# A change to a kernel

A Trainium2 kernel in raw Bass. Each change is traced through the code before it is run; then its result is given, and at the end why.

## The inputs

From the reference program:

~~~python
D_MODEL = 2048
BATCH = 1
SEQ = 256
DEPTH = 1
CHUNK = 64
Q_BLOCK = 128
N_MIXERS = 3
RMS_EPS = 1e-6
SB_HEADS = 16
SB_HEAD_DIM = D_MODEL // SB_HEADS
HG_HEADS = 16
HG_KEY_DIM = D_MODEL // HG_HEADS
HG_VAL_DIM = D_MODEL // HG_HEADS
HG_WIDTH = HG_HEADS * HG_KEY_DIM
MLA_HEADS = 16
MLA_NOPE = 128
MLA_ROPE = 64
MLA_V = 128
MLA_Q_RANK = 768
MLA_KV_RANK = 512
ROPE_THETA = 10000.0
D_FF = 4 * D_MODEL
MIX_WIDTH = D_MODEL
POOL_WIDTH = MIX_WIDTH // 2
POOL_WINDOWS = (2, 4, 8, 16)
POOL_GROUPS = len(POOL_WINDOWS)
POOL_GROUP_DIM = POOL_WIDTH // POOL_GROUPS
NSA_HEADS = 16
NSA_HEAD_DIM = (MIX_WIDTH - POOL_WIDTH) // NSA_HEADS
NSA_KV_GROUPS = 4
NSA_Q_PER_KV = NSA_HEADS // NSA_KV_GROUPS
KV_WIDTH = NSA_KV_GROUPS * NSA_HEAD_DIM
N_BRANCH = 3
CMP_BLOCK = 32
CMP_STRIDE = 16
CMP_HIDDEN = 256
SEL_BLOCK = 64
N_SEL = 8
WINDOW = 512
FORCE_SCORE = 1e4
IN_SPLITS = (POOL_WIDTH, NSA_HEADS * NSA_HEAD_DIM) + (KV_WIDTH,) * 6 + (NSA_HEADS * N_BRANCH,)
REL_BUCKETS = 32
def setup_inputs(seed=0):
    out = dict(first_inputs(seed))
    for name, value in second_inputs(seed + 1).items():
        if name != "x":
            out[name + "_2"] = value
    return out
def setup_inputs(seed=0):
    import zlib
    import numpy as np
    out = dict(_drawn_inputs(seed))
    spreads = {}
    factors = {'mix_norm_w_2': 2.977,
     'q_norm_w_2': 8.0,
     'k_norm_w_2': 8.0,
     'cmp_k_pos_2': 5.661,
     'cmp_k_b1_2': 35.467,
     'cmp_v_b1_2': 64.0,
     'pool_scale_2': 8.637,
     'ffn_norm_w_2': 16.879,
     'ple_norm_w_2': 64.0,
     'rel_bias_2': 2.975,
     'cmp_v_pos_2': 8.0}
    for name, (base, spread) in spreads.items():
        noise = np.random.default_rng([zlib.crc32(name.encode()), seed]).standard_normal(out[name].shape)
        drawn = base * np.exp(spread * noise) if base else spread * noise
        out[name] = __import__('jax').numpy.asarray(drawn.astype(out[name].dtype))
    for name, factor in factors.items():
        out[name] = (out[name] * factor).astype(out[name].dtype)
    return out
~~~

## The kernel

This version passes the check below. Parts that the changes do not touch are left out, as marked.

~~~python
from contextlib import ExitStack
import numpy as np
import concourse.bass as bass
from concourse import mybir
P = 128
F32 = mybir.dt.float32
U32 = mybir.dt.uint32
ALU = mybir.AluOpType
ACT = mybir.ActivationFunctionType
AX_X = mybir.AxisListType.X
S = 256
D = 2048
MT = S // P
KC = D // P
# ... lines 15 to 20 left out
TRI_W = 384
# ... lines 22 to 28 left out
PH, NK, TOPK = 8, 128, 16
SLOTS = PH * TOPK
EG = 2
GROUPS = 4
J_QKV, J_WO, J_W1, J_W2, J_W1B, J_W2B, J_WIN = 0, 12, 16, 24, 32, 40, 48
J_CMP, J_WOUT, J_WQ, J_GATE = 56, 57, 61, 65
# ... lines 35 to 39 left out
X = {}
_n = 0
for _name, _count in _uses:
    X[_name] = _n
# ... lines 44 to 46 left out
def used(j, d=0):
    return 4 + 8 * (j + 1) + 8 * d
# ... lines 49 to 83 left out
def build(nc, a, out, line_dram):
    with ExitStack() as ctx:
        def sem(name):
            return ctx.enter_context(nc.semaphore(name))
        placed = [(nc.sbuf_base + 63) // 64 * 64]
        def place(name, cols, dt=F32, offset=None):
            at_ = placed[0] if offset is None else offset
# ... lines 91 to 98 left out
        vrows, _ = place("vrows", 16384, offset=raw_at)
# ... lines 100 to 103 left out
        best, _ = place("best", KC * S, offset=al_at)
        big, big_at = place("big", 16384)
# ... lines 106 to 117 left out
        rstd = place("rstd", MT)[0]
# ... lines 119 to 125 left out
        psc, b1c, posT = gT[:, 80:88], gT[:, 88:92], gT[:, 92:124]
        gates = place("gates", MT * WIN_REST)[0]
        nrm = place("nrm", 3 * 64)[0]
        idx = gbc[:, 0:MT * SLOTS].bitcast(U32)
        gts = gbc[:, MT * SLOTS:2 * MT * SLOTS]
        idxc = place("idxc", GROUPS * EG, U32)[0]
        hcur = place("hcur", GROUPS * EG)[0]
# ... lines 133 to 137 left out
        iota16 = cst[:, 4 * P + TRI_W:]
        def v3(t, o, x, y):
            return t[:, o:o + x * y].rearrange("p (x y) -> p x y", x=x)
# ... lines 141 to 184 left out
        qp = [v3(big, n * 1024, 4, S) for n in range(2)]
        scm = [[v3(big, 4096 + m * 1024 + j * 512, 4, P) for j in range(2)] for m in range(MT)]
        scm2 = [v3(big, 6144 + m * 512, 4, P) for m in range(MT)]
        scr = [[v3(eacc, 3072 + j * 512, 4, P) for j in range(2)],
               [v3(eacc, 1024 + j * 512, 4, P) for j in range(2)],
# ... lines 190 to 196 stand in the diff
        topf = v3(gbc, 1536, 8, TOPK)
        bv = v3(gbc, 1664, HH, TOPK)
        bp = v3(gbc, 1728, HH, TOPK).bitcast(U32)
        pq = v3(gbc, 1792, HH, TOPK).bitcast(U32)
        pf = gbc[:, 1856:1920]
        i1 = gbc[:, 1920:1984]
        i2 = gbc[:, 1984:2048]
# ... lines 204 to 211 stand in the diff
        Ahw = v3(eacc, 0, KC, S)
        Alw = v3(best, 0, KC, S)
        plew = (tm[:, 0, :].rearrange("p (k s) -> p k s", k=KC), Alw[:, :, P:S])
        pin = v3(gbc, 1536, MT, 256)
        pT = Ahw[:, 0:4, P:S]
# ... lines 217 to 223 left out
        split_done = sem("split_done")
        parts_used = sem("parts_used")
# ... lines 226 to 254 left out
        dve_link = sem("dve_link")
# ... lines 256 to 279 left out
        scm_moved = sem("scm_moved")
        best_shift = sem("best_shift")
        best_exp = sem("best_exp")
        idx_ready = sem("idx_ready")
        diag_ready = [sem(f"diag_ready{g}") for g in range(GROUPS)]
        idx_copied = sem("idx_copied")
        u_landed = [sem(f"u_landed{g}") for g in range(GROUPS)]
        v_landed = [sem(f"v_landed{g}") for g in range(GROUPS)]
        dots_done = [sem(f"dots_done{g}") for g in range(GROUPS)]
        gelu_done = [sem(f"gelu_done{g}") for g in range(GROUPS)]
        v_done = [sem(f"v_done{g}") for g in range(GROUPS)]
# ... lines 291 to 311 left out
        def wait_aux_evac(eng, k, more=0):
            eng.wait_ge(aux_evac[k % 4], k // 4 + 1 + more)
        def wait_acc_evac(eng, n, more=0):
            eng.wait_ge(acc_evac[n % 2], 2 * (n // 2) + 4 + more)
        block = ctx.enter_context(nc.Block())
        @block.sync
        def _(sp):
            def unit(j, q, dst, src, wait=True, d=0):
                if wait:
                    sp.wait_ge(split_done, 8 * j + 2 * q + 2 + d * 8)
# ... lines 322 to 363 left out
            sp.wait_ge(parts_used, used(J_WIN + 7))
# ... lines 365 to 376 left out
            sp.wait_ge(parts_used, used(J_WOUT))
# ... lines 378 to 380 left out
            per = SLOTS // (GROUPS * EG)
            sp.wait_ge(dots_done[GROUPS - 1], EG * per)
# ... lines 383 to 387 left out
            sp.wait_ge(u_landed[GROUPS - 1], 16 * EG * MT * per)
            for q in range(4):
                if q % 2 == 0:
                    sp.wait_ge(v_done[q // 2], MT * per * EG + EG)
# ... lines 392 to 401 left out
        def _(act):
            links = [0]
            def link(ins):
                links[0] += 1
                ins.then_inc(act_link, 1)
                act.wait_ge(act_link, links[0])
# ... lines 408 to 416 left out
            def squares(src, cols, sums, junk):
                for m in range(MT):
                    nc.scalar.activation(junk[m], src[:, m, cols], ACT.Square, accum_out=sums(m)).then_inc(sq_done, 1)
# ... lines 420 to 426 left out
            def conv(j, hq, d=0, width=512):
                act.wait_ge(w_landed[hq // 2], landed(j, hq // 2, d))
                act.wait_ge(parts_used, 8 * j + hq + 1 + d * 8)
                nc.scalar.copy(whv[hq % 4][:, :, 0:width], raw_half[hq][:, :, 0:width]).then_inc(hi_done, 1)
            def first(j, d=0, width=512):
                for hq in range(4):
                    conv(j, hq, d, width)
            def second(j, d=0, width=512, between=None, at=4):
                for hq in range(4, 8):
                    conv(j, hq, d, width)
                    if hq == at and between is not None:
                        between()
            def take_tile(name, gain, n):
                for c in range(4 * n, 4 * n + 4):
                    k = X[name] + c // 2
                    act.wait_ge(aux_done, k + 1)
                    nc.scalar.activation(Ah_v[:, c, :], aux(k)[:, (c % 2) * S:(c % 2 + 1) * S], ACT.Copy,
                                         scale=gT[:, 16 * gain + c:16 * gain + c + 1]).then_inc(a_hi, 1)
# ... lines 445 to 461 left out
            def weights_exp(g):
                wait_aux_evac(act, X["sb"] + 12 * g + 7)
                nc.scalar.activation(at, at, ACT.Exp).then_inc(at_ready, 1)
            def outputs_hi(g):
                for h in range(4):
                    k = X["sb"] + 12 * g + 8 + h
                    act.wait_ge(aux_done, k + 1)
                    nc.scalar.copy(O_[0][:, 4 * g + h, :], aux(k)[:, 0:S]).then_inc(o_hi, 1)
            def softplus_log(g):
# ... lines 471 to 473 left out
                nc.scalar.activation(ee, ee, ACT.Exp, scale=-1.0).then_inc(soft_ready, 1)
                act.wait_ge(soft_ready, 3 * g + 2)
                nc.scalar.activation(ee, ee, ACT.Ln, bias=1.0).then_inc(soft_ready, 1)
            def values_evac(g):
                va = A_QKV + 3 * g + 2
                act.wait_ge(parts_used, used(J_QKV + 3 * g + 2))
# ... lines 480 to 512 left out
            act.sem_inc(h_ready, 2)
            for half, (j1, j2, a1, a2) in enumerate(((J_W1, J_W2, A_W1, A_W2), (J_W1B, J_W2B, A_W1B, A_W2B))):
                for n in range(8):
                    second(j1 + n, between=(lambda: take_tile("norm1", 1, 3)) if half + n == 0 else None, at=5)
                    first(j1 + n + 1)
                    act.wait_ge(parts_used, used(j1 + n))
# ... lines 519 to 524 left out
                    nc.scalar.copy(hTh[:, n * 1024:n * 1024 + 1024], z).then_inc(h_hi, 1)
# ... lines 526 to 538 left out
            for n in range(8):
# ... lines 540 to 547 left out
                act.wait_ge(parts_used, used(J_WIN + n))
                ps = [banks[2 * (n % 2) + m] for m in range(MT)]
                for m in range(MT):
# ... lines 551 to 563 left out
                    else:
                        nc.scalar.activation(gates[:, m * WIN_REST:(m + 1) * WIN_REST], ps[m][:, 0:WIN_REST],
                                             ACT.Sigmoid, scale=rmix[:, m:m + 1]).then_inc(acc_evac[n % 2], 1)
# ... lines 567 to 570 left out
            for c in range(8):
                k = X["pool"] + c // 2
                act.wait_ge(aux_done, k + 1)
                nc.scalar.activation(Ah_v[:, c, :], aux(k)[:, (c % 2) * S:(c % 2 + 1) * S], ACT.Copy,
                                     scale=psc[:, c:c + 1]).then_inc(a_hi, 1)
# ... lines 576 to 585 left out
            nc.scalar.activation(cex3, csc3, ACT.Exp).then_inc(cmp_exp, 1)
            def wout_conv(w):
                conv(J_WOUT + w // 8, w % 8)
            def exps(u):
                g, q, r, gq = att_unit(u)
                act.wait_ge(s_ready, u + 1)
                for b in range(2):
                    sums = 8 + 8 * (gq % 2) + 4 * b + r
                    nrm_max = 2 * (u % 4) + b
                    nc.scalar.activation(sA[u % 4][:, b, 0:P * (q + 1)], sA[u % 4][:, b, 0:P * (q + 1)], ACT.Exp,
                                         scale=-1.0, bias=nrm[:, nrm_max:nrm_max + 1],
                                         accum_out=nrm[:, sums:sums + 1]).then_inc(e_ready, 1)
            def take_turned(u):
# ... lines 599 to 602 left out
                nc.scalar.copy(pA[u % 4][:, 0:n, :], banks[4 + turn_use(u) % 2][:, 0:n * P].rearrange(
                    "p (n s) -> p n s", n=n)).then_inc(p_ready, 1)
            def out_hi(g):
                act.wait_ge(turned, out_turn_use(g) + 1)
                nc.scalar.copy(Ah_v[:, 8 + 2 * g:10 + 2 * g, :], banks[4 + out_turn_use(g) % 2][:, :].rearrange(
# ... lines 608 to 610 left out
            for s in range(40):
                if s < 32:
                    exps(s)
                if s == 1:
                    act.wait_ge(co_done, 2)
                    for n in range(2):
                        nc.scalar.copy(ob[:, 0, n * 512:n * 512 + 512], banks[n][:, :]).then_inc(co_taken[0], 1)
# ... lines 618 to 624 left out
            act.dma_start(gbc[:, :], a["ffn_norm_w"].rearrange("(o d) -> o d", o=1).broadcast_to((P, D))
                          ).then_inc(gbc_landed, 16)
            for n in range(NT):
                for w in range(20 + 4 * n, 24 + 4 * n):
                    if w < 32:
                        wout_conv(w)
                    else:
                        conv(J_WQ, w - 32)
                    if w in (25, 29):
# ... lines 634 to 639 stand in the diff
                    act.wait_ge(aux_done, k + 1)
                    nc.scalar.copy(homes[m], aux(k)[:, :].rearrange("p (h k) -> p h k", h=4)).then_inc(aux_evac[k % 4], 1)
            for j in range(4):
                for hq in range(4, 8):
                    conv(J_WQ + j, hq)
                    if j == 0 and hq < 6:
                        take_tile("norm3", 3, hq - 2)
                    if j in (1, 2) and hq == 5:
# ... lines 648 to 653 stand in the diff
                    root(3)
                act.wait_ge(parts_used, used(J_WQ + j))
# ... lines 656 to 668 stand in the diff
                                     scale=rstd[:, m:m + 1]).then_inc(gelu_done[g], 1)
            def gate_hi(m, n, bank, turned_, hi_):
                act.wait_ge(turned_, n + 1)
                for c in range(4):
                    kc = 4 * n + c
                    nc.scalar.activation(Ah_v[:, kc, m * P:(m + 1) * P], bank[:, c * P:(c + 1) * P], ACT.Copy,
                                         scale=gT[:, 64 + kc:65 + kc]).then_inc(hi_, 1)
            def final_squares(m):
                for n in range(NT):
                    act.wait_ge(peer_added, 4 * m + n + 1)
                    nc.scalar.activation(junk[m][n], xf[m][:, n * 512:n * 512 + 512].rearrange("p (c s) -> p c s", c=4),
                                         ACT.Square, accum_out=ss[:, m * NT + n:m * NT + n + 1]).then_inc(sq_done, 1)
            def final_root(m):
                act.wait_ge(ms_ready, 5 + m)
                nc.scalar.activation(rt[:, m:m + 1], ms[:, m:m + 1], ACT.Sqrt).then_inc(rt_ready, 1)
            def take_projected(m):
                for n in range(NT):
                    act.wait_ge(pp_done, 4 + 4 * m if m else n + 1)
                    nc.scalar.copy(pp[m][:, n * 512:n * 512 + 512], banks[(n + 1) % 4][:, :]).then_inc(pp_taken, 1)
            per = SLOTS // (GROUPS * EG)
            best_weights(0)
            for i in range(per // 2):
# ... lines 691 to 698 stand in the diff
            for i in range(5):
                for g in range(GROUPS):
                    gelus(1, i, g)
                if i == 0:
                    final_squares(0)
                elif i == 1:
                    for n in range(NT):
                        gate_hi(0, n, banks[n], x0_turned, x0_hi)
                elif i == 2:
# ... lines 708 to 710 left out
            with act.Fori(5, per) as i:
                for g in range(GROUPS):
                    gelus(1, i, g)
            first(J_GATE)
# ... lines 715 to 718 left out
            for n in range(NT):
                second(J_GATE + n)
                if n < 3:
                    first(J_GATE + n + 1)
# ... lines 723 to 726 left out
                for m in range(MT):
                    if n == NT - 1 and m == 0:
                        act.wait_ge(last_first, 1)
                    else:
                        act.wait_ge(parts_used, used(J_GATE + n))
                    nc.scalar.activation(sg[n % 2][m], banks[2 * (n % 2) + m][:, :], ACT.Sigmoid, scale=r4[:, m:m + 1]
                                         ).then_inc(acc_evac[n % 2], 1)
        @block.vector
        def _(dve):
            links = [0]
            def link(ins):
                links[0] += 1
                ins.then_inc(dve_link, 1)
                dve.wait_ge(dve_link, links[0])
            V_ = nc.vector
            def rms(n, squares):
                dve.wait_ge(sq_done, squares)
                link(V_.tensor_reduce(ms[:, :], v3(ss, 0, MT, NT), AX_X, ALU.add))
                V_.tensor_scalar(ms[:, :], ms[:, :], 1.0 / D, EPS, ALU.mult, ALU.add).then_inc(ms_ready, 1)
                dve.wait_ge(rt_ready, n + 1)
                link(V_.reciprocal(rstd[:, :], rt[:, :]))
            def conv(j, hq, d=0, width=512):
                split_jobs = j - (j > J_CMP)
                dve.wait_ge(hi_done, 8 * split_jobs + hq + 1 + d * 8)
                V_.tensor_tensor(wlv[hq % 4][:, :, 0:width], raw_half[hq][:, :, 0:width], whf[hq % 4][:, :, 0:width],
                                 ALU.subtract).then_inc(split_done, 1)
            def first(j, d=0, width=512):
                for hq in range(4):
                    conv(j, hq, d, width)
            def second(j, d=0, width=512, between=None, at=4):
                for hq in range(4, 8):
                    conv(j, hq, d, width)
                    if hq == at and between is not None:
                        between()
            def take_tile(name, gain, h0, n):
                for c in range(4 * n, 4 * n + 4):
                    k = X[name] + c // 2
                    if c % 2 == 0:
                        dve.wait_ge(a_hi, h0 + c + 2)
# ... lines 766 to 770 left out
            def add_tile(end, a_index, n):
                dve.wait_ge(parts_used, end)
# ... lines 773 to 776 left out
            def add_scaled_tile(end, a_index, n, scale):
                dve.wait_ge(parts_used, end)
                cols = slice(n * 512, n * 512 + 512)
                for m in range(MT):
                    V_.scalar_tensor_tensor(xr[:, m, cols], banks[2 * (a_index % 2) + m][:, :], scale[:, m:m + 1],
                                            xr[:, m, cols], ALU.mult, ALU.add).then_inc(acc_evac[a_index % 2], 1)
            def add_to_scaled_tile(end, a_index, n, scale):
                dve.wait_ge(parts_used, end)
# ... lines 785 to 814 left out
            def take_outputs(g):
                for h in range(4):
                    k = X["sb"] + 12 * g + 8 + h
                    dve.wait_ge(o_hi, 4 * g + h + 1)
                    at_ = slice((4 * g + h) * S, (4 * g + h + 1) * S)
                    hi = slice(1024 + (4 * g + h) * S, 1024 + (4 * g + h + 1) * S)
                    V_.tensor_tensor(tmp_r[:, at_], aux(k)[:, 0:S], hTlf[:, hi], ALU.subtract).then_inc(aux_evac[k % 4], 1)
            def masked_logits(g):
                for h in range(4):
                    k = X["sb"] + 12 * g + h
                    dve.wait_ge(aux_done, k + 1)
                    V_.tensor_tensor(zm[:, h, :], aux(k)[:, 0:TRI_W], neg, ALU.add).then_inc(aux_evac[k % 4], 1)
            for g in range(SB_GROUPS):
# ... lines 828 to 838 left out
                dve.wait_ge(parts_used, used(jq))
                for b in range(2):
                    V_.scalar_tensor_tensor(qT[:, 2 * b:2 * b + 2, :], banks[2 * (qa % 2) + b][:, :].rearrange(
                        "p (h s) -> p h s", h=2), SB_SCALE, rows, ALU.mult, ALU.mult).then_inc(acc_evac[qa % 2], 1)
                second(jq + 1)
                first(jq + 2)
                dve.wait_ge(parts_used, used(jq + 1))
                for b in range(2):
                    V_.tensor_tensor(kT[:, 2 * b:2 * b + 2, :], banks[2 * (ka % 2) + b][:, :].rearrange(
                        "p (h s) -> p h s", h=2), rows, ALU.mult).then_inc(acc_evac[ka % 2], 1)
                second(jq + 2, between=lambda: masked_logits(g), at=5)
                dve.wait_ge(soft_ready, 3 * g + 3)
                V_.scalar_tensor_tensor(sp, zm, 0.0, ee, ALU.max, ALU.add).then_inc(sp_ready, 1)
# ... lines 852 to 861 left out
            for half, (j1, j2, a1, a2) in enumerate(((J_W1, J_W2, A_W1, A_W2), (J_W1B, J_W2B, A_W1B, A_W2B))):
                for n in range(8):
# ... lines 864 to 867 left out
                    V_.tensor_tensor(h, h, h, ALU.mult).then_inc(h_squared, 1)
# ... lines 869 to 875 left out
                    V_.tensor_tensor(hTl[:, cols], h, hThf[:, cols], ALU.subtract).then_inc(h_ready, 1)
                for n in range(NT):
# ... lines 878 to 883 left out
                    if half:
# ... lines 885 to 888 left out
                        for m in range(MT):
                            V_.tensor_tensor(xr[:, m, cols], xr[:, m, cols], gbc[:, cols], ALU.mult).then_inc(x2_ready, 1)
            def final_and_mix_norms():
                dve.wait_ge(sq_done, 30)
                link(V_.tensor_reduce(ms[:, :], v3(ss, 0, MT, NT), AX_X, ALU.add))
                V_.tensor_scalar(ms[:, :], ms[:, :], 1.0 / D, EPS, ALU.mult, ALU.add).then_inc(ms_ready, 1)
# ... lines 895 to 900 left out
                V_.tensor_scalar(ms[:, :], ms[:, :], 1.0 / D, EPS, ALU.mult, ALU.add).then_inc(ms_ready, 1)
                dve.wait_ge(rt_ready, 3)
                link(V_.reciprocal(rmix[:, :], rt[:, :]))
                V_.tensor_tensor(rmix[:, :], rmix[:, :], rfin[:, :], ALU.mult).then_inc(rmix_ready, 1)
# ... lines 905 to 934 left out
            V_.scalar_tensor_tensor(qn3, qn3, DK ** -0.5, qnw[:, :].unsqueeze(1).broadcast_to((P, 32, DK)),
                                    ALU.mult, ALU.mult).then_inc(qk_norm, 1)
# ... lines 937 to 982 left out
            V_.tensor_scalar(nrm[:, 48:49], nrm[:, 48:49], 1.0 / DK, EPS, ALU.mult, ALU.add).then_inc(head_ms, 1)
# ... lines 984 to 1038 left out
            def logits(u):
# ... lines 1040 to 1044 left out
                for b in range(2):
                    last = V_.tensor_tensor_reduce(
                        out=sA[u % 4][:, b, 0:w], in0=banks[6 + u % 2][:, b * S:b * S + w], in1=TB[:, 4 * g + r, S - w:S],
                        scale=-1.0, scalar=3e38, op0=ALU.add, op1=ALU.min,
                        accum_out=nrm[:, 2 * (u % 4) + b:2 * (u % 4) + b + 1])
# ... lines 1050 to 1068 left out
            def out_lo(g):
                dve.wait_ge(a_hi, H_MIX + 8 + 2 * g + 2)
                V_.tensor_tensor(Al_v[:, 8 + 2 * g:10 + 2 * g, :], banks[4 + out_turn_use(g) % 2][:, :].rearrange(
                    "p (c s) -> p c s", c=2), Ahf[:, 8 + 2 * g:10 + 2 * g, :], ALU.subtract).then_inc(o_split, 1)
            for s in range(40):
                if s and s % 8 == 0 and s <= 32:
                    n = s // 8 - 1
                    add_to_scaled_tile(used(J_WOUT - 1) + 4 * (n + 1), A_WOUT + 2 * n, n, rfin)
# ... lines 1077 to 1089 left out
            for n in range(NT):
                for w in range(20 + 4 * n, 24 + 4 * n):
                    if w < 32:
                        wout_conv(w)
                    else:
                        conv(J_WQ, w - 32)
                    if w in (25, 29):
                        take_tile("norm3", 3, H_NORM3, n - 1)
                add_tile(used(J_WOUT - 1) + 16 + 4 * (n + 1), A_WOUT + 8 + n, n)
            def best_keys(m, f0, src, work):
                fs = range(4)
                for f in fs:
                    last = V_.max(topv[m][:, f0 + f, 0:8], src[:, f, :])
                link(last)
                for f in fs:
                    V_.max_index(topi[m][:, f0 + f, 0:8], topv[m][:, f0 + f, 0:8], src[:, f, :])
                for f in fs:
                    last = V_.match_replace(work[:, f, :], topv[m][:, f0 + f, 0:8], src[:, f, :], -3e38)
                link(last)
                for f in fs:
                    last = V_.max(topv[m][:, f0 + f, 8:16], work[:, f, :])
                link(last)
# ... lines 1112 to 1166 stand in the diff
                    take_tile("norm3", 3, H_NORM3, hq - 2)
            for u in range(4):
                k = X["skt"] + u
                dve.wait_ge(aux_done, k + 1)
                V_.tensor_copy(skT[:, 4 * u:4 * u + 4, :], aux(k)[:, :].rearrange("p (n s) -> p n s", n=4)
                               ).then_inc(aux_evac[k % 4], 1)
            conv(J_WQ + 1, 0)
            conv(J_WQ + 1, 1)
            dve.wait_ge(sq_done, 40)
            dve.wait_ge(gbc_landed, 32)
            for m in range(MT):
                link(V_.tensor_tensor(xn[:, m, :], xr[:, m, :], gbc[:, :], ALU.mult))
                conv(J_WQ + 1, 2 + m)
            rms(3, 40)
# ... lines 1181 to 1234 stand in the diff
                                 gts[:, bass.ds(i * (GROUPS * EG) + (m * SLOTS + g * EG), EG)], ALU.mult
                                 ).then_inc(w_done, 1)
                dve.wait_ge(w_done, GROUPS * m * per + g + 1 + i * GROUPS)
                dve.wait_ge(v_done[g], EG * m * per + EG + i * EG)
                for b in range(EG):
                    V_.tensor_scalar(diag[m][g][b], ident, wcur[:, g * EG + b:g * EG + b + 1], None, ALU.mult
                                     ).then_inc(diag_ready[g], 1)
            def gate_lo(m, n, bank, hi_, lo_):
                dve.wait_ge(hi_, 4 * n + 4)
                for c in range(4):
                    kc = 4 * n + c
                    lo = V_.scalar_tensor_tensor(Al_v[:, kc, m * P:(m + 1) * P], bank[:, c * P:(c + 1) * P],
                                                 gT[:, 64 + kc:65 + kc], Ahf[:, kc, m * P:(m + 1) * P],
                                                 ALU.mult, ALU.subtract)
                lo.then_inc(lo_, 1)
            def sums_out(m):
                dve.wait_ge(v_done[GROUPS - 1], EG * (m + 1) * per + EG)
                for n in range(NT):
                    V_.tensor_copy(xf[m][:, n * 512:n * 512 + 512], banks[4 * m + n][:, :]).then_inc(peer_added, 1)
            def final_mean(m):
                dve.wait_ge(sq_done, 44 + 4 * m)
                link(V_.tensor_reduce(ms[:, m:m + 1], ss[:, m * NT:(m + 1) * NT], AX_X, ALU.add))
                V_.tensor_scalar(ms[:, m:m + 1], ms[:, m:m + 1], 1.0 / D, EPS, ALU.mult, ALU.add).then_inc(ms_ready, 1)
# ... lines 1258 to 1275 stand in the diff
                    dots(0, i, g)
                    weights(0, i, g)
            for i in range(5):
                for g in range(GROUPS):
                    dots(1, i, g)
                    weights(1, i, g)
                if i == 0:
                    sums_out(0)
                elif i == 1:
# ... lines 1285 to 1287 left out
                elif i == 2:
                    dve.wait_ge(p_turned, 1)
                    V_.tensor_copy(pT, banks[0][:, :].rearrange("p (n s) -> p n s", n=4)).then_inc(p_moved, 1)
                elif i == 3:
                    final_factor(0)
            with dve.Fori(5, per) as i:
                for g in range(GROUPS):
                    dots(1, i, g)
                    weights(1, i, g)
            conv(J_GATE, 0)
            conv(J_GATE, 1)
            sums_out(1)
            conv(J_GATE, 2)
            conv(J_GATE, 3)
# ... lines 1302 to 1306 left out
            for n in range(NT):
                second(J_GATE + n)
                if n < 3:
                    first(J_GATE + n + 1)
                for m in range(MT):
# ... lines 1312 to 1315 left out
                    V_.tensor_tensor(xf[m][:, cols], xf[m][:, cols], s, ALU.add).then_inc(out_ready, 1)
        @block.tensor
        def _(pe):
            def acc_free(n, more):
                pe.wait_ge(acc_evac[n % 2], 2 * (n // 2) + 2 + more)
            def rows_job(j, n, x=None, width=512, first=True, last=True, k0=0, jd=0, am=0,
# ... lines 1322 to 1325 left out
                for hq in range(8):
# ... lines 1327 to 1329 left out
                    pe.wait_ge(split_done, 8 * j + hq + 9 + jd * 8)
# ... lines 1331 to 1340 left out
                    mm.then_inc(parts_used, 1)
            def cols_job(j, n, jd=0, am=0, before=None):
                acc_free(n, am)
                xh, xl = A_
                for hq in range(8):
# ... lines 1346 to 1348 left out
                    pe.wait_ge(split_done, 8 * j + hq + 9 + jd * 8)
# ... lines 1350 to 1360 left out
                    mm.then_inc(parts_used, 1)
# ... lines 1362 to 1371 left out
            for pair in acc_evac:
                pe.sem_inc(pair, 2)
            pe.sem_inc(parts_used, 4)
# ... lines 1375 to 1455 left out
            def flips(piece):
                pe.wait_ge(xp_landed[piece % 2], 16 * (piece // 2 + 1))
# ... lines 1458 to 1535 left out
            pe.sem_inc(split_done, 8)
            pe.sem_inc(parts_used, 8)
# ... lines 1538 to 1626 left out
            def wout_part(w):
# ... lines 1628 to 1636 left out
                pe.wait_ge(split_done, 8 * j + hq + 9)
# ... lines 1638 to 1645 left out
                mm.then_inc(parts_used, 1)
# ... lines 1647 to 1663 left out
            pe.sem_inc(acc_evac[1], 8)
# ... lines 1665 to 1697 left out
            def sum_rows(m, i, last=False):
                for g in range(GROUPS):
                    pe.wait_ge(v_landed[g], 16 * EG * (m * per + 1) + i * (16 * EG))
                    for b in range(EG):
                        pe.wait_ge(diag_ready[g], EG * m * per + b + 1 + i * EG)
# ... lines 1703 to 1705 left out
                        mm.then_inc(v_done[g], 1)
            per = SLOTS // (GROUPS * EG)
            wait_aux_evac(pe, X["psc"] + 7)
# ... lines 1709 to 1765 left out
            for hq in range(4):
                pe.wait_ge(split_done, 8 * J_GATE + hq + 9)
                gate_part(0, hq, 0)
                turn_final(1, hq, banks[4 + hq], x1_turned)
            for hq in range(4):
                pe.wait_ge(x1_lo, hq // 2 + 1)
                gate_part(0, hq, 1).then_inc(parts_used, 1)
            for hq in range(4, 8):
                pe.wait_ge(split_done, 8 * J_GATE + hq + 9)
                pe.wait_ge(x1_lo, hq // 2 + 1)
                gate_part(0, hq, 0)
                gate_part(0, hq, 1).then_inc(parts_used, 1)
            for n in range(1, NT - 1):
                rows_job(J_GATE + n, A_GATE + n)
            n = NT - 1
            acc_free(A_GATE + n, 0)
            for hq in range(4):
                pe.wait_ge(split_done, 8 * (J_GATE + n) + hq + 9)
                gate_part(n, hq, 0)
                gate_part(n, hq, 1).then_inc(parts_used, 1)
            for hq in range(4, 8):
                pe.wait_ge(split_done, 8 * (J_GATE + n) + hq + 9)
                mm = gate_part(n, hq, 0)
            mm.then_inc(last_first, 1)
            for hq in range(4, 8):
                gate_part(n, hq, 1).then_inc(parts_used, 1)
        @block.gpsimd
        def _(pool):
            nc.gpsimd.memset(idxc[:, :], 0).then_inc(split_done, 8)
            pool.wait_ge(qk_norm, 2)
# ... lines 1796 to 1805 stand in the diff
                                      ).then_inc(idx_copied, 1)
                pool.wait_ge(idx_copied, 1)
                pool.sem_clear(idx_copied)
            def rows_u(g):
                for b in range(EG):
                    nc.gpsimd.indirect_dma_start(
                        out=ubuf[g][b], out_offset=None, in_=a["peer_u"],
                        in_offset=bass.IndirectOffsetOnAxis(ap=idxc[:, g * EG + b:g * EG + b + 1], axis=0),
                    ).then_inc(u_landed[g], 16)
            def rows_v(g):
                for b in range(EG):
                    nc.gpsimd.indirect_dma_start(
                        out=vbuf[g][b], out_offset=None, in_=a["peer_v"],
# ... lines 1819 to 1846 stand in the diff
            "mlp_w1": "mlp_w1", "mlp_w2": "mlp_w2", "p": "p_2", "mix_norm_w": "mix_norm_w_2", "w_in": "w_in_2",
            "q_norm_w": "q_norm_w_2", "k_norm_w": "k_norm_w_2", "cmp_k_pos": "cmp_k_pos_2", "cmp_k_w1": "cmp_k_w1_2",
            "cmp_k_b1": "cmp_k_b1_2", "cmp_k_w2": "cmp_k_w2_2", "cmp_v_pos": "cmp_v_pos_2", "cmp_v_w1": "cmp_v_w1_2",
            "cmp_v_b1": "cmp_v_b1_2", "cmp_v_w2": "cmp_v_w2_2", "pool_w": "pool_w_2", "pool_scale": "pool_scale_2",
            "w_out": "w_out_2", "ffn_norm_w": "ffn_norm_w_2", "peer_w_q": "peer_w_q_2",
# ... lines 1852 to 1875 left out
~~~

## The check

Each version is built for the chip and then run in the instruction-level simulator with its race detector on. The run must end, and the outputs must be finite and agree with the reference within bounds. A version can fail by a data race, a semaphore race, a deadlock, NaN or inf, wrong values, a read of memory that it has not written, or a refusal by the build. The simulator fills memory that was never written with NaN and refuses most reads of bytes that still belong to an earlier tile. The race detector takes semaphore waits and drains, with what follows from them, as order. Queue order serves between TensorE's matmuls and transposes, except in the row-tile case below; on another engine it does not order a compute instruction's write after an earlier compute instruction's read, whatever the distance. It also counts as data races, when nothing orders them, two engines on one PSUM bank and 32-partition quadrant, reads included; two matmuls from different row tiles of one tiling mode into one bank and quadrant; and two Pool instructions in which different Q7 cores both read or both write the same 16 partitions, the cores being counted from each operand's start partition. A wait on an engine's compute instruction covers its earlier compute instructions. Most reads of SBUF or PSUM bytes last written under another tensor's name are refused, padding included.

## Change 1, to the kernel above

~~~diff
--- before.py
+++ after.py
@@ -190,7 +190,9 @@
                [v3(eacc, 2048 + j * 512, 4, P) for j in range(2)]]
         HH = PH // 2
         SH = HH * TOPK
-        early = (v3(big, 8192, 4, P), v3(big, 8704, HH, 256), v3(big, 9728, HH, 256), v3(big, 10752, SH, TOPK))
+        early = (v3(big, 8192, 4, P), v3(big, 8704, 2, 256), v3(big, 9216, 2, 256), v3(big, 9728, 2 * TOPK, TOPK))
+        scr_b = v3(best, 3584, 4, P)
+        blocks = ((0, 0, 2), (0, 2, 2), (0, 4, 4), (1, 0, 4), (1, 4, 4))
         late = (v3(best, 0, 4, P), v3(best, 512, HH, 256), v3(best, 1536, HH, 256), v3(best, 2560, SH, TOPK))
         topv = [v3(gbc, 512 + m * 512, 16, TOPK) for m in range(MT)]
         topi = [v3(gbc, 768 + m * 512, 16, TOPK).bitcast(U32) for m in range(MT)]
@@ -204,8 +206,8 @@
         bs = nrm[:, 0:12]
         def rows_in(t, pair):
             return [t[:, s * 2048:(s + 1) * 2048] for s in pair]
-        ubuf = [rows_in(big, (0, 1)), rows_in(big, (2, 6)), rows_in(vrows, (4, 5)), rows_in(vrows, (6, 7))]
-        vbuf = [rows_in(vrows, (0, 1)), rows_in(vrows, (2, 3)), rows_in(big, (3, 4)), rows_in(big, (5, 7))]
+        ubuf = [rows_in(big, (6, 7)), rows_in(big, (5, 4)), rows_in(vrows, (4, 5)), rows_in(vrows, (6, 7))]
+        vbuf = [rows_in(vrows, (0, 1)), rows_in(vrows, (2, 3)), rows_in(big, (0, 1)), rows_in(big, (2, 3))]
         xn = tm
         diag = [[[home[:, o + (g * EG + b) * P:o + (g * EG + b + 1) * P] for b in range(EG)] for g in range(GROUPS)]
                 for home, o in ((eacc, 0), (gbc, 512))]
@@ -634,6 +636,10 @@
                         take_tile("norm3", 3, n - 1)
                 wait_acc_evac(act, A_WOUT + 8 + n)
                 tile_squares(n, ss)
+            def best_weights(block):
+                act.wait_ge(best_shift, block + 1)
+                m, h0, nh = blocks[block]
+                nc.scalar.activation(bv[:, 0:nh], bv[:, 0:nh], ACT.Exp, scale=rstd[:, m:m + 1]).then_inc(best_exp, 1)
             def take_scores(j, homes):
                 for m in range(MT):
                     k = X["psc"] + 2 * j + m
@@ -648,6 +654,8 @@
                         take_scores(j - 1, [scm[m][j - 1] for m in range(MT)])
                     if j == 3 and hq == 5:
                         take_scores(2, scm2)
+                if j == 3:
+                    best_weights(0)
                 if j < 3:
                     first(J_WQ + j + 1)
                 if j == 0:
@@ -656,13 +664,11 @@
                 for b in range(2):
                     nc.scalar.copy(qp[j % 2][:, 2 * b:2 * b + 2, :], banks[2 * (j % 2) + b][:, :].rearrange(
                         "p (f s) -> p f s", f=2)).then_inc(acc_evac[j % 2], 1)
+            nc.scalar.copy(scr_b, scm[0][1]).then_inc(scm_moved, 1)
             nc.scalar.copy(eacc[:, 3072:4096], big[:, 5120:6144]).then_inc(scm_moved, 1)
             for m in range(MT):
                 nc.scalar.copy(scr[1 + m][0], scm2[m]).then_inc(scm_moved, 1)
             take_scores(3, [scr[1 + m][1] for m in range(MT)])
-            def best_weights(block):
-                act.wait_ge(best_shift, block + 1)
-                nc.scalar.activation(bv, bv, ACT.Exp, scale=rstd[:, block // 2:block // 2 + 1]).then_inc(best_exp, 1)
             def gelus(m, i, g):
                 act.wait_ge(dots_done[g], EG * (m * per + 1) + i * EG)
                 nc.scalar.activation(hgel[:, g * EG:(g + 1) * EG], hcur[:, g * EG:(g + 1) * EG], ACT.Gelu,
@@ -691,8 +697,8 @@
                 for g in range(GROUPS):
                     gelus(0, i, g)
                     step = GROUPS * i + g
-                    if step in (10, 18, 26):
-                        best_weights((step - 2) // 8)
+                    if step in (6, 14, 22, 30):
+                        best_weights((step + 2) // 8)
             with act.Fori(per // 2, per) as i:
                 for g in range(GROUPS):
                     gelus(0, i, g)
@@ -1112,55 +1118,65 @@
                 for f in fs:
                     last = V_.max_index(topi[m][:, f0 + f, 8:16], topv[m][:, f0 + f, 8:16], work[:, f, :])
                 link(last)
-            def pair_sums(m, hh, cand):
-                link(V_.tensor_copy(topf, topi[m][:, 8 * hh:8 * hh + 8, :]))
-                t4 = topv[m][:, 8 * hh:8 * hh + 8, :].rearrange("p (h b) k -> p h b k", b=2)
-                for h in range(HH):
+            def pair_sums(block, cand):
+                m, h0, nh = blocks[block]
+                tf = topf[:, 0:2 * nh, :]
+                link(V_.tensor_copy(tf, topi[m][:, 2 * h0:2 * (h0 + nh), :]))
+                t4 = topv[m][:, 2 * h0:2 * (h0 + nh), :].rearrange("p (h b) k -> p h b k", b=2)
+                for h in range(nh):
                     last = V_.tensor_tensor(cand[:, h, :].rearrange("p (i j) -> p i j", i=TOPK),
                                             t4[:, h, 0, :].unsqueeze(2).broadcast_to((P, TOPK, TOPK)),
                                             t4[:, h, 1, :].unsqueeze(1).broadcast_to((P, TOPK, TOPK)), ALU.add)
                 link(last)
-                for h in range(HH):
+                for h in range(nh):
                     last = V_.max(bv[:, h, 0:8], cand[:, h, :])
                 link(last)
-            def first_pairs(cand, candw):
-                for h in range(HH):
+            def first_pairs(block, cand, candw):
+                nh = blocks[block][2]
+                for h in range(nh):
                     V_.max_index(bp[:, h, 0:8], bv[:, h, 0:8], cand[:, h, :])
-                for h in range(HH):
+                for h in range(nh):
                     last = V_.match_replace(candw[:, h, :], bv[:, h, 0:8], cand[:, h, :], -3e38)
                 link(last)
-            def second_pairs(candw):
-                for h in range(HH):
+            def second_pairs(block, candw):
+                nh = blocks[block][2]
+                for h in range(nh):
                     last = V_.max(bv[:, h, 8:16], candw[:, h, :])
                 link(last)
-                for h in range(HH):
+                for h in range(nh):
                     last = V_.max_index(bp[:, h, 8:16], bv[:, h, 8:16], candw[:, h, :])
                 link(last)
-            def pair_keys(part, op, arg, res, oh):
-                f4 = topf[:, :, :].rearrange("p (h b) k -> p h b k", b=2)
-                link(V_.tensor_scalar(pq, bp, arg, None, op))
-                link(V_.tensor_copy(pf, pq[:, :, :].rearrange("p h k -> p (h k)")))
-                link(V_.tensor_tensor(oh, pf.unsqueeze(2).broadcast_to((P, SH, TOPK)),
-                                      iota16.unsqueeze(1).broadcast_to((P, SH, TOPK)), ALU.is_equal))
-                oh4 = oh[:, :, :].rearrange("p (h k) t -> p h k t", h=HH)
-                for h in range(HH):
+            def pair_keys(block, part, op, arg, res, oh):
+                nh = blocks[block][2]
+                ns = nh * TOPK
+                f4 = topf[:, 0:2 * nh, :].rearrange("p (h b) k -> p h b k", b=2)
+                link(V_.tensor_scalar(pq[:, 0:nh], bp[:, 0:nh], arg, None, op))
+                link(V_.tensor_copy(pf[:, 0:ns], pq[:, 0:nh, :].rearrange("p h k -> p (h k)")))
+                link(V_.tensor_tensor(oh[:, 0:ns], pf[:, 0:ns].unsqueeze(2).broadcast_to((P, ns, TOPK)),
+                                      iota16.unsqueeze(1).broadcast_to((P, ns, TOPK)), ALU.is_equal))
+                oh4 = oh[:, 0:ns, :].rearrange("p (h k) t -> p h k t", h=nh)
+                for h in range(nh):
                     last = V_.tensor_tensor(oh4[:, h], oh4[:, h], f4[:, h, part, :].unsqueeze(1).broadcast_to(
                         (P, TOPK, TOPK)), ALU.mult)
                 link(last)
-                link(V_.tensor_reduce(res, oh, AX_X, ALU.add))
-            def expert_numbers(m, hh):
-                at_ = m * SLOTS + hh * SH
-                V_.scalar_tensor_tensor(idx[:, at_:at_ + SH], i1, float(NK), i2, ALU.mult, ALU.add).then_inc(idx_ready, 1)
-                link(V_.tensor_copy(bs[:, 0:HH], bv[:, :, 0]))
-                V_.tensor_tensor(bv, bv, bs[:, 0:HH].unsqueeze(2).broadcast_to((P, HH, TOPK)), ALU.subtract
-                                 ).then_inc(best_shift, 1)
-            def expert_weights(m, hh):
-                dve.wait_ge(best_exp, 2 * m + hh + 1)
-                link(V_.tensor_reduce(bs[:, HH:2 * HH], bv, AX_X, ALU.add))
-                link(V_.reciprocal(bs[:, 2 * HH:3 * HH], bs[:, HH:2 * HH]))
-                at_ = m * SLOTS + hh * SH
-                link(V_.tensor_tensor(gts[:, at_:at_ + SH].rearrange("p (h k) -> p h k", h=HH), bv,
-                                      bs[:, 2 * HH:3 * HH].unsqueeze(2).broadcast_to((P, HH, TOPK)), ALU.mult))
+                link(V_.tensor_reduce(res[:, 0:ns], oh[:, 0:ns], AX_X, ALU.add))
+            def expert_numbers(block):
+                m, h0, nh = blocks[block]
+                ns = nh * TOPK
+                at_ = m * SLOTS + h0 * TOPK
+                V_.scalar_tensor_tensor(idx[:, at_:at_ + ns], i1[:, 0:ns], float(NK), i2[:, 0:ns], ALU.mult, ALU.add
+                                        ).then_inc(idx_ready, 1)
+                link(V_.tensor_copy(bs[:, 0:nh], bv[:, 0:nh, 0]))
+                V_.tensor_tensor(bv[:, 0:nh], bv[:, 0:nh], bs[:, 0:nh].unsqueeze(2).broadcast_to((P, nh, TOPK)),
+                                 ALU.subtract).then_inc(best_shift, 1)
+            def expert_weights(block):
+                m, h0, nh = blocks[block]
+                dve.wait_ge(best_exp, block + 1)
+                link(V_.tensor_reduce(bs[:, HH:HH + nh], bv[:, 0:nh], AX_X, ALU.add))
+                link(V_.reciprocal(bs[:, 2 * HH:2 * HH + nh], bs[:, HH:HH + nh]))
+                at_ = m * SLOTS + h0 * TOPK
+                link(V_.tensor_tensor(gts[:, at_:at_ + nh * TOPK].rearrange("p (h k) -> p h k", h=nh), bv[:, 0:nh],
+                                      bs[:, 2 * HH:2 * HH + nh].unsqueeze(2).broadcast_to((P, nh, TOPK)), ALU.mult))
             for hq in range(4, 8):
                 conv(J_WQ, hq)
                 if hq < 6:
@@ -1181,54 +1197,54 @@
             second(J_WQ + 1)
             wait_aux_evac(dve, X["psc"] + 0)
             best_keys(0, 0, scm[0][0], early[0])
-            first(J_WQ + 2)
-            second(J_WQ + 2)
-            wait_aux_evac(dve, X["psc"] + 2)
-            best_keys(0, 4, scm[0][1], early[0])
-            conv(J_WQ + 3, 0)
-            conv(J_WQ + 3, 1)
-            pair_sums(0, 0, early[1])
-            conv(J_WQ + 3, 2)
-            conv(J_WQ + 3, 3)
-            conv(J_WQ + 3, 4)
-            first_pairs(early[1], early[2])
-            conv(J_WQ + 3, 5)
-            second_pairs(early[2])
-            conv(J_WQ + 3, 6)
-            pair_keys(0, ALU.logical_shift_right, 4, i1, early[3])
-            conv(J_WQ + 3, 7)
-            pair_keys(1, ALU.bitwise_and, 15, i2, early[3])
-            expert_numbers(0, 0)
-            expert_weights(0, 0)
+            conv(J_WQ + 2, 0)
+            conv(J_WQ + 2, 1)
+            pair_sums(0, early[1])
+            conv(J_WQ + 2, 2)
+            first_pairs(0, early[1], early[2])
+            conv(J_WQ + 2, 3)
+            second_pairs(0, early[2])
+            conv(J_WQ + 2, 4)
+            pair_keys(0, 0, ALU.logical_shift_right, 4, i1, early[3])
+            conv(J_WQ + 2, 5)
+            pair_keys(0, 1, ALU.bitwise_and, 15, i2, early[3])
+            expert_numbers(0)
+            conv(J_WQ + 2, 6)
+            conv(J_WQ + 2, 7)
             def route(step):
-                block = step // 8
-                piece, m, hh = step % 8, block // 2, block % 2
+                block, piece = step // 8 + 1, step % 8
+                m, h0, nh = blocks[block]
                 work, cand, candw, oh = late
-                scores = scr[0] if block == 2 else scr[1 + m]
-                if piece == 0:
-                    best_keys(m, 8 * hh, scores[0], work)
+                scores = scr[0] if block == 3 else scr[1 + m]
+                if block == 1:
+                    if piece == 0:
+                        best_keys(0, 4, scr_b, work)
+                elif piece == 0:
+                    best_keys(m, 2 * h0, scores[0], work)
                 elif piece == 1:
-                    best_keys(m, 8 * hh + 4, scores[1], work)
-                elif piece == 2:
-                    pair_sums(m, hh, cand)
+                    best_keys(m, 2 * h0 + 4, scores[1], work)
+                if piece == 2:
+                    pair_sums(block, cand)
                 elif piece == 3:
-                    first_pairs(cand, candw)
+                    first_pairs(block, cand, candw)
                 elif piece == 4:
-                    second_pairs(candw)
+                    second_pairs(block, candw)
                 elif piece == 5:
-                    pair_keys(0, ALU.logical_shift_right, 4, i1, oh)
+                    pair_keys(block, 0, ALU.logical_shift_right, 4, i1, oh)
                 elif piece == 6:
-                    pair_keys(1, ALU.bitwise_and, 15, i2, oh)
-                    expert_numbers(m, hh)
-                else:
-                    expert_weights(m, hh)
+                    pair_keys(block, 1, ALU.bitwise_and, 15, i2, oh)
+                    expert_numbers(block)
+                elif piece == 7:
+                    expert_weights(block)
             per = SLOTS // (GROUPS * EG)
+            def dot(m, g, b):
+                V_.tensor_tensor_reduce(out=ubuf[g][b], in0=ubuf[g][b], in1=xn[:, m, :], scale=1.0,
+                                        scalar=0.0, op0=ALU.mult, op1=ALU.add,
+                                        accum_out=hcur[:, g * EG + b:g * EG + b + 1]).then_inc(dots_done[g], 1)
             def dots(m, i, g):
                 dve.wait_ge(u_landed[g], 16 * EG * (m * per + 1) + i * (16 * EG))
                 for b in range(EG):
-                    V_.tensor_tensor_reduce(out=ubuf[g][b], in0=ubuf[g][b], in1=xn[:, m, :], scale=1.0,
-                                            scalar=0.0, op0=ALU.mult, op1=ALU.add,
-                                            accum_out=hcur[:, g * EG + b:g * EG + b + 1]).then_inc(dots_done[g], 1)
+                    dot(m, g, b)
             def weights(m, i, g):
                 dve.wait_ge(gelu_done[g], m * per + 1 + i)
                 V_.tensor_tensor(wcur[:, g * EG:(g + 1) * EG], hgel[:, g * EG:(g + 1) * EG],
@@ -1258,18 +1274,32 @@
             def final_factor(m):
                 dve.wait_ge(rt_ready, 5 + m)
                 V_.reciprocal(r4[:, m:m + 1], rt[:, m:m + 1]).then_inc(r4_ready, 1)
+            for hq in range(6):
+                conv(J_WQ + 3, hq)
+            dve.wait_ge(u_landed[0], 16 * EG)
+            dot(0, 0, 0)
+            conv(J_WQ + 3, 6)
+            dot(0, 0, 1)
+            conv(J_WQ + 3, 7)
+            dots(0, 0, 1)
+            expert_weights(0)
+            weights(0, 0, 0)
+            weights(0, 0, 1)
+            dve.wait_ge(scm_moved, 1)
+            route(0)
             for i in range(per // 2):
                 for g in range(GROUPS):
-                    dots(0, i, g)
-                    if g:
-                        weights(0, i, g - 1)
                     step = GROUPS * i + g
-                    if step == 4:
-                        dve.wait_ge(scm_moved, 3)
+                    if step >= 2:
+                        dots(0, i, g)
+                        if g and step > 2:
+                            weights(0, i, g - 1)
+                    if step == 8:
+                        dve.wait_ge(scm_moved, 4)
                         wait_aux_evac(dve, X["psc"] + 6)
                         wait_aux_evac(dve, X["psc"] + 7)
-                    if 4 <= step < 28:
-                        route(step + 4)
+                    if step >= 1:
+                        route(step)
                 weights(0, i, GROUPS - 1)
             with dve.Fori(per // 2, per) as i:
                 for g in range(GROUPS):
@@ -1796,10 +1826,7 @@
             nc.gpsimd.memset(flat[:, :, :, NCMP:], 0.0).then_inc(pads_ready, 1)
             wait_aux_evac(pool, X["qt"] + 3)
             nc.gpsimd.memset(big[:, 3584:3840], 0.0).then_inc(pads_ready, 1)
-            pool.wait_ge(parts_used, used(J_WQ + 3))
             per = SLOTS // (GROUPS * EG)
-            for g in range(GROUPS):
-                pool.sem_inc(v_done[g], EG)
             def take_experts(m, i, g):
                 nc.gpsimd.tensor_copy(idxc[:, g * EG:(g + 1) * EG],
                                       idx[:, bass.ds(i * (GROUPS * EG) + (m * SLOTS + g * EG), EG)]
@@ -1819,28 +1846,41 @@
                         in_offset=bass.IndirectOffsetOnAxis(ap=idxc[:, g * EG + b:g * EG + b + 1], axis=0),
                     ).then_inc(v_landed[g], 16)
             pool.wait_ge(idx_ready, 1)
-            pool.wait_ge(scm_moved, 3)
+            for g in range(2):
+                take_experts(0, 0, g)
+                rows_u(g)
+            for g in range(2):
+                pool.wait_ge(split_done, 8 * J_GATE + 4 * g + 4)
+                rows_v(g)
+            pool.wait_ge(parts_used, used(J_WQ + 3))
+            for g in range(GROUPS):
+                pool.sem_inc(v_done[g], EG)
+            for g in range(2, GROUPS):
+                take_experts(0, 0, g)
+                rows_u(g)
             wait_aux_evac(pool, X["psc"] + 6)
             wait_aux_evac(pool, X["psc"] + 7)
-            for g in range(GROUPS):
-                take_experts(0, 0, g)
-                rows_u(g)
-                rows_v(g)
+            rows_v(2)
+            pool.wait_ge(scm_moved, 4)
+            rows_v(3)
             def more_rows(m, i):
                 for g in range(GROUPS):
                     pool.wait_ge(v_done[g], EG * m * per + EG + i * EG)
                     take_experts(m, i, g)
                     rows_u(g)
                     rows_v(g)
-            with pool.Fori(1, per // 2) as i:
+            with pool.Fori(1, per // 4) as i:
                 more_rows(0, i)
             pool.wait_ge(idx_ready, 2)
+            with pool.Fori(per // 4, per // 2) as i:
+                more_rows(0, i)
+            pool.wait_ge(idx_ready, 3)
             with pool.Fori(per // 2, per) as i:
                 more_rows(0, i)
-            pool.wait_ge(idx_ready, 3)
+            pool.wait_ge(idx_ready, 4)
             with pool.Fori(0, per // 2) as i:
                 more_rows(1, i)
-            pool.wait_ge(idx_ready, 4)
+            pool.wait_ge(idx_ready, 5)
             with pool.Fori(per // 2, per) as i:
                 more_rows(1, i)
 _SQUEEZE = {"x": "x", "sb_w_qkv": "sb_w_qkv", "sb_w_o": "sb_w_o", "norm_mix": "norm_mix", "norm_mlp": "norm_mlp",
~~~

### Trace

**1. Hunks in order.**
- a. `early` shrinks to 2 heads: big 8192..8704, 8704..9216, 9216..9728, 9728..10240. New `scr_b` = best 3584..4096. New table `blocks` with five entries.
- b. Gather slots of 2048 columns. `ubuf[0]` = big 6,7; `ubuf[1]` = big 5,4; `vbuf[2]` = big 0,1; `vbuf[3]` = big 2,3; the vrows slots are unchanged.
- c. ACT: `best_weights` is defined earlier on `bv[:, 0:nh]`, and `best_weights(0)` is called at j == 3.
- d. ACT: a new copy `scr_b <- scm[0][1]` increments `scm_moved`, total 4.
- e. ACT loop: `best_weights` at steps 6, 14, 22, 30, for blocks 1..4.
- f. DVE: the routing helpers take `block`. Block 0 runs between the convs of J_WQ+2, and `route` covers blocks 1..4.
- g. DVE: the first dots and weights are hoisted among the convs of J_WQ+3.
- h. Pool: the first gathers are issued before `parts_used`, and there are five `idx_ready` waits.

**2. The surviving ACT call.** The context lines print `per = SLOTS // (GROUPS * EG)`, then `best_weights(0)`, then `for i in range(per // 2):`. The hunk at 691 starts at `for g in range(GROUPS):`, and no hunk removes that call. So `best_weights(0)` runs twice: at j == 3 and again before the loop. `best_exp` gets six increments (0, 0, 1, 2, 3, 4), against waits `block + 1` for 1..5. Both calls wait only on `best_shift >= 1`.

**3. What the second call touches.** It reads and writes `bv[:, 0:2]` in place. DVE's `expert_weights(0)` waits `best_exp >= 1`, which the first call meets. It then reads `bv[:, 0:2]` in `tensor_reduce` and again in the `gts` multiply. Is the second Exp ordered after those reads? ACT's waits between the two calls are these:
- `act.wait_ge(parts_used, used(J_WQ + 3))`. PE's last part waits `split_done >= 8*j + hq + 9` with hq = 7, so it covers DVE's `conv(J_WQ + 3, 7)` and what precedes it.
- `aux_done` in `take_scores(3, …)`. The PE lines behind it are left out. The printed PE-facing DVE signals at this point are `split_done` from the convs, all issued before `expert_weights(0)`.

In DVE's order `conv(J_WQ + 3, 7)` comes first, then `dots(0, 0, 1)`, then `expert_weights(0)`. ACT's next wait on later DVE work is `dots_done` in `gelus`, which stands after the second call. The other direction needs `best_exp >= 2` or a wait on a later ACT compute instruction, and DVE first has one in `weights(0, 0, 0)` (`gelu_done[0] >= 1`), which stands after those reads. Neither order is established, so ACT's write to `bv[:, 0:2]` and DVE's reads are unordered. This is a data race.

**4. Is a deadlock met instead?** DVE's `weights(0, 0, 0)` waits `gelu_done[0] >= 1`.
- `gelus(0, 0, 0)` needs `dots_done[0] >= 2`, given by the two hoisted `dot` calls, and needs ACT to be past `parts_used`, which needs only the convs already issued.
- `dot(0, 0, 0)` waits `u_landed[0] >= 32`. Pool issues `rows_u(0)` after `idx_ready >= 1`, given by `expert_numbers(0)` before `conv(J_WQ + 2, 6)`.
- ACT's first `best_weights(0)` at j == 3 waits `best_shift >= 1`, from the same function.
- `weights` waits `v_done[g] >= 2`, which Pool's `sem_inc` gives after `parts_used`.
- Pool's `split_done` waits are 8·65+4 = 524 and 528. `conv(J_WQ + 3, hq)` completes at 8·64+hq+9 = 521+hq, so these are hq = 3 and hq = 7, both reached.

Execution gets as far as the accesses of step 3.

**5. Early `ubuf` gathers into big 4..7.** `ubuf[1]` slot 4 is 8192..10240, exactly the new `early` area, and slot 5 is 10240..12288. Pool waits `idx_ready >= 1`, which comes from a DVE instruction after every linked use of `early[0..3]`, and such a wait covers the earlier DVE instructions. Slots 6,7 lie above `qp` (0..2048), `scm` (4096..6144) and `scm2` (6144..7168). Any other users of big 10240..16384 during the J_WQ jobs would be defined in lines left out. The printed lines close this one for `early`.

**6. `vbuf[0]`, `vbuf[1]` into vrows 0..8192.** `vrows` is placed at `offset=raw_at`. The waits at 524 and 528 cover DVE's convs hq 0..3 and 0..7 of the last job, and DVE's conv waits on `hi_done`, so ACT's reads of the raw halves are covered as well. The layout of `raw_half` is left out. `ubuf[2]` and `ubuf[3]` follow `parts_used`, which covers all eight convs.

**7. `vbuf[2]`, `vbuf[3]`.** `vbuf[2]` (0..4096) overlaps `qp`. It is issued after `wait_aux_evac` on psc+6 and psc+7, the evacuations of the last score matmuls. `vbuf[3]` (4096..8192) overlaps `scm` and `scm2` and is issued after `scm_moved >= 4`. That count covers the four ACT copies out of those areas. DVE's read of `scm[0][0]` precedes `idx_ready`. Both are ordered.

**8. `scr_b`.** `late` ends at 2560 + 64·16 = 3584, so `scr_b` does not overlap it and ends at the 4096 bound of `best`. The ACT copy follows `parts_used >= used(J_WQ + 3)`, after PE's use of the aliased operand. DVE reads it in `route(0)` after `scm_moved >= 1`, and this copy is the first increment. The source `scm[0][1]` was written by ACT in `take_scores(1, …)` at j = 2. It is fp32 SBUF to SBUF, which is legal on ACT.

**9. Index coverage.** One trip i uses 8 slots.
- Block 0 gives slots 0..31, i = 0..3, matching `Fori(1, 4)`.
- Block 1 (`at_` = 32) gives slots 32..63, i = 4..7, after `idx_ready >= 2` from `route(6)`.
- Block 2 gives slots 64..127, from `route(14)`.
- Blocks 3 and 4 come from steps 22 and 30.

`weights(0, 4, 0)` first needs block 1 gates at step 17, and `route(7)` wrote them. Dots and weights are each issued once per (i, g): 0 and 1 hoisted, then step 2 dots, and step 3 `weights(0, 0, 2)`. The counts hold.

**10. Later effects of the extra increment.** `expert_weights(1)` at step 7 waits `best_exp >= 2`. The duplicate call already meets that, so it does not wait for `best_weights(1)`, which would be the third increment. DVE reads `bv` unordered with ACT's Exp for block 1, and every later block is shifted by one in the same way. This gives further races and gates from un-exponentiated values. The first wait, `best_exp >= 1`, passes a value the semaphore later exceeds through the same engine's next increment. Increments come from one engine in order, so that is not an ambiguous wait.

**11. Forecast.** The first fault met is the duplicate `best_weights(0)`. It writes `bv[:, 0:2]` with no semaphore path to or from the reads in `expert_weights(0)`, and that holds on every schedule. The shifted `best_exp` races of step 10 and the wrong gate values come later. A semaphore complaint on `best_exp` is a lesser possibility. A data race on `bv` is expected.

Verdict before the run: it fails with a data race (chance of passing: 4 in 100).

### Result

The version failed with a data race.

~~~text
RaceCondition: Single-core race (core 0)
WRITE(gbc_64) without proper synchronization with prior op READ(gbc_64) which is DVE instruction #1082, but this WRITE is only synchronized with DVE instructions through #1075.
Prior Instruction I-5172 : DVE TensorTensor wait:S[dve_link]>=91 out=[dt.float32@gbc_64_set+256:[[2048, 128], [1, 32]]] in=[dt.float32@gbc_64_set+1664:[[2048, 128], [1, 32]], dt.float32@nrm_80_set+8:[[192, 128], [1, 2], [0, 16]]] op=AluOpType.mult  update:S[dve_link]++1
Current Instruction I-2908 : ACT Activation wait:S[best_shift]>=1 out=[dt.float32@gbc_64_set+1664:[[2048, 128], [1, 32]]] in=[dt.float32@gbc_64_set+1664:[[2048, 128], [1, 32]], 0, dt.float32@rstd_71_set:[[2, 128], [1, 1]], 0] func=ActivationFunctionType.Exp  update:S[best_exp]++1
~~~

## Trying a fix

Steps 2 and 3 found it. I-2908 is the surviving second `best_weights(0)`, an Exp over `bv[:, 0:2]` at gbc+1664. I-5172, DVE #1082, is the `gts` multiply of `expert_weights(0)`. ACT is ordered only through #1075. Deleting the call also restores the `best_exp` counts of step 10.

~~~diff
--- before.py
+++ after.py
@@ -693,5 +693,4 @@
                     nc.scalar.copy(pp[m][:, n * 512:n * 512 + 512], banks[(n + 1) % 4][:, :]).then_inc(pp_taken, 1)
             per = SLOTS // (GROUPS * EG)
-            best_weights(0)
             for i in range(per // 2):
                 for g in range(GROUPS):
~~~

One Exp per block remains, so `best_exp` reaches 1 to 5 in step with `block + 1`. Block 1's Exp at step 6 follows `expert_numbers(1)` in `route(6)`, and `route(7)` then waits for it. The deletion removes no increment that another wait needs. The remaining risk is a fault hidden behind the race, likely in the moved gather slots of `big` or in their later users among left-out lines. A pass is the likelier result. Chance of passing: 82 in 100.

The patched version passed the check.

The run confirms that the deleted `best_weights(0)` was the fault the check met, and that no other was hidden behind it for the check to report; the patched version was not run on a chip. The patch cures the fault: block 0 gets one Exp. It adds no wait and gives up no part of the change. The forecast's risk in the moved slots of `big`, a guess at left-out lines, did not show in this run.

## Why change 1 failed

The rule comes from the check and from the Trainium skill, "Trainium Architecture — The Big Picture": engines run in parallel and synchronize only through semaphores. An in-place write on ACT therefore needs a semaphore path to DVE's reads of `bv` that use its result and one from DVE's last read of the values that it replaces. The second Exp has neither for the reads in `expert_weights(0)`.

In the original kernel the line before the loop was the only call for block 0, and `expert_weights` waited for its increment.

A chip would be harmed too (not run): block 0 can be exponentiated twice, and the extra increment can release `expert_weights(1)` to `expert_weights(4)` before their own Exp.

The trace in hindsight. Steps 2 and 3 decided it: the first found the surviving call and counted six increments against five waits, and the second named the accesses to `bv` that the message prints.

Step 3 rested on left-out PE lines behind `aux_done`; the message bears out that they do not order ACT behind the read. The doubt about a semaphore race on `best_exp` is settled in part: the data race came first, and the patched version has no extra increment. Steps 5, 6 and 8 rested on left-out layouts of `big`, `raw_half` and the alias under `best`; the patched version keeps those accesses and passes, which settles them for the simulator only. The shifted count of step 10 goes with the deleted line.

To carry over. When a change moves a call earlier, look in the unchanged lines for the old call site, then count the increments of its semaphore against the waits. A leftover in-place call may write with no order against the reader, and its extra increment can let later waits on that semaphore pass one increment early.
